# A change to a kernel

A Trainium2 kernel in raw Bass. Each change is traced through the code before it is run; then its result is given, and at the end why.

## The inputs

From the reference program:

~~~python
D_MODEL = 1024
BATCH = 1
SEQ = 128
DEPTH = 2
DEC_BATCH = 1
DEC_SEQ = 256
PAST_LEN = 128
GRID_W = 64
N_EVEN = (DEPTH + 1) // 2
N_ODD = DEPTH // 2
H_RET = 4
RET_DK = 128
RET_DV = 128
RET_W = H_RET * RET_DV
RET_CHUNK = 128
H_DIFF = 4
DIFF_QK = 64
DIFF_V = 128
DIFF_W = H_DIFF * DIFF_V
Q_BLOCK = 128
ROPE_BASE = 10000.0
HY_BANDS = 16
HY_EMB = 1 + 2 * HY_BANDS
HY_FH = 64
HY_DECAY_TARGET = 1e-2
HY_FAST = 0.3
HY_SLOW = 1.5
HY_SHIFT = 0.05
N_EXPERTS = 16
N_GROUPS = 4
TOP_K = 2
D_FF_EXPERT = 512
ALPHA = (2 * DEPTH) ** 0.25
BETA = (8 * DEPTH) ** -0.25
LN_EPS = 1e-5
kernel_name = 'hybrid_retention_diffattn_hyena_moe_diffusion_step'
~~~

The reference program's inputs, by name, type and shape:

~~~text
x_prompt: float32 [1, 128, 1024]
x_sample: float32 [1, 256, 1024]
cache_diff_k: float32 [1, 1, 128, 4, 128]
cache_diff_v: float32 [1, 1, 128, 4, 128]
state_ret_fwd: float32 [1, 1, 4, 128, 128]
state_ret_bwd: float32 [1, 1, 4, 128, 128]
c: float32 [1, 1024]
c_ctx: float32 [1024]
ada_w: float32 [2, 1024, 6144]
ada_b: float32 [2, 6144]
ln_w: float32 [2, 2, 1024]
ln_b: float32 [2, 2, 1024]
ev_w_in: float32 [1, 1024, 3584]
ev_w_out: float32 [1, 1024, 1024]
ret_decay_fwd: float32 [1, 4]
ret_decay_bwd: float32 [1, 4]
ret_gn_w: float32 [1, 512]
diff_lambda: float32 [1, 4, 64]
diff_subln_w: float32 [1, 128]
hy_w_in: float32 [1, 1024, 3072]
hy_conv_w: float32 [1, 3, 3072]
hy_conv_b: float32 [1, 3072]
hy_ffn_w1: float32 [1, 33, 64]
hy_ffn_b1: float32 [1, 64]
hy_ffn_w2: float32 [1, 64, 64]
hy_ffn_b2: float32 [1, 64]
hy_ffn_w3: float32 [1, 64, 2048]
hy_freq: float32 [1, 64]
hy_filter_bias: float32 [1, 1024]
hy_w_out: float32 [1, 1024, 1024]
router_w: float32 [1024, 16]
router_bias: float32 [16]
moe_w_gate: float32 [2, 16, 1024, 512]
moe_w_up: float32 [2, 16, 1024, 512]
moe_w_down: float32 [2, 16, 512, 1024]
~~~

## The kernel

This version passes the check below. Parts that the changes do not touch are left out, as marked.

~~~python
import math
from contextlib import ExitStack
import concourse.bass as bass
from concourse import mybir
import numpy as np
F32 = mybir.dt.float32
I32 = mybir.dt.int32
ACT = mybir.ActivationFunctionType
ALU = mybir.AluOpType
AX = mybir.AxisListType.X
P = 128
D = 1024
KT = D // P
NT = 3
T = NT * P
# ... lines 16 to 21 left out
BLK = 128
MAX_BLOCKS = NE + 2 * T // BLK
HY_T = 24
FH = 64
# ... lines 26 to 50 left out
def constants():
# ... lines 52 to 58 left out
    n_ctx, n_smp = 2 * CTX - 1, 2 * (T - CTX) - 1
# ... lines 60 to 93 left out
    for L in (CTX, T - CTX):
# ... lines 95 to 97 left out
        feats.append(np.concatenate([t, np.cos(ang), -np.sin(ang)], axis=-1).T)
        deltas = np.abs(np.linspace(math.log(1e-2) / 1.5, math.log(1e-2) / 0.3, D, dtype=np.float32)).astype(np.float64)
        wins.append(np.exp(-t * deltas[None, :]) + 0.05)
    feats = np.concatenate(feats, axis=1)
    win = np.concatenate(wins, axis=0)
    return {k: np.ascontiguousarray(v, dtype=np.float32) for k, v in
            dict(c_keep=keep, c_mix=mix, c_dft=dft, c_feat=feats, c_win=win).items()}
def trunk_program(nc, a, out):
    ctx = ExitStack()
    with ctx:
        def sb(name, shape, dt=F32):
            return ctx.enter_context(nc.sbuf_tensor(name, shape, dt))
        def sem(name):
            return ctx.enter_context(nc.semaphore(name))
        ring = sb("ring", [P, RING, CHUNK])
        x = sb("x", [P, NT, D])
        hT = sb("hT", [P, KT, T])
# ... lines 115 to 119 left out
        bank = [ctx.enter_context(nc.psum_tensor(f"bank{i}", [P, 512], F32))[:, :] for i in range(8)]
        slots = nc.dram_tensor("slot_rows", [(MAX_BLOCKS + 2) * BLK, D], F32).ap()
        gates = nc.dram_tensor("gate_rows", [2, 2, 2, D], F32).ap()
        def at(off, *dims, rows=P, src=arena):
            n = math.prod(dims)
            v = src[0:rows, off:off + n]
            if len(dims) == 2:
                return v.rearrange("p (a b) -> p a b", b=dims[1])
            if len(dims) == 3:
                return v.rearrange("p (a b c) -> p a b c", b=dims[1], c=dims[2])
            return v
        top = [0]
        def tiny(*dims, rows=P):
            off = top[0]
            top[0] += math.prod(dims)
            return at(off, *dims, rows=rows, src=small)
# ... lines 136 to 139 left out
        hf = hT[:, :, :].rearrange("p k t -> p (k t)")
# ... lines 141 to 158 left out
        hy_cols = tiny(104)
        ffn_cols = tiny(3, rows=FH)
        ada_bias = at(0, 6 * D, rows=2)
        mod_rows = [at(6144, 6 * D, rows=2), ada_bias]
        cond_rows = at(18432, P, rows=16)
        hy_rows = at(18560, P, rows=104)
        proj = at(0, NT, EV_CHUNKS, 512)
        QR, KR, VR, GR, QD, KD, VD = range(EV_CHUNKS)
        mixc = at(12288, M_N)
        qdT = at(10752, H, T)
        kdT = at(12288, H, T)
# ... lines 170 to 177 left out
        zeros = at(18432, D, rows=BLK)
        decay_bwd = s1[:, 0]
        qrT = at(0, H, T, src=hf)
        krT = at(1536, H, T, src=hf)
        rope_tmp = at(0, 512, src=xf)
        qxi = at(0, 4, H, P, src=xf)
        kz23 = at(2048, 2, 512, src=xf)
        ck_raw = at(2560, 512, src=xf)
        probs = at(0, 2, 2, 384, src=xf)
        adiff = at(1536, 2, 384, src=xf)
        adT = at(2304, 2, 384, src=xf)
        h_tok = at(0, NT, D)
        slot_in = at(3072, D, rows=BLK)
        slot_inT = at(4096, KT, BLK)
        silu_g = at(5120, FT * BLK)
        act_T = at(5632, FT, BLK)
        yT = at(6144, KT, BLK)
        slot_out = at(7168, D, rows=BLK)
        picked = at(8192, NT, 2, D)
# ... lines 197 to 207 stand in the diff
        arg = at(16384, T, rows=FH)
        turns = at(16768, T, rows=FH)
        sinT = at(19072, T, rows=FH)
        w1 = at(9216, FH, rows=EMB)
        w2 = at(9344, FH, rows=FH)
        LN_AT = [(0, 4096), (14336, None), (6144, 10240), (14336, None)]
        R0 = 9000
        def rt(k, *dims):
            return at(R0 + 48 * k, *dims)
        score, sel, selm, eq, oh0, oh1, mask, soff = [rt(k, NT, NE) for k in range(8)]
        hi2, lo2 = rt(8, NT * NG, 2), rt(9, NT * NG, 2)
        m1, m2, gs, pen = [at(R0 + 480 + 12 * k, NT * NG) for k in range(4)]
# ... lines 220 to 235 left out
        ring_full = [sem(f"ring_full{s}") for s in range(RING)]
        const_in, x_in, mix_in, hy_in_s, adab_in = [sem(n) for n in ("const_in", "x_in", "mix_in", "hy_in", "adab_in")]
        mixc_in, ck_in = sem("mixc_in"), sem("ck_in")
        act_chain, dve_chain = sem("act_chain"), sem("dve_chain")
        cond_act, condT_mm, condT_rdy = sem("cond_act"), sem("condT_mm"), sem("condT_ready")
        ada_mm, mod_row, modT_mm, modT_rdy = sem("ada_mm"), sem("mod_row"), sem("modT_mm"), sem("modT_ready")
        gate_out = sem("gate_out")
        xT_mm, hT_act, hT_dve = sem("xT_mm"), sem("hT_act"), sem("hT_dve")
        lg_rdy, tab_act, tab_dve = sem("lg_ready"), sem("tab_act"), sem("tab_dve")
        proj_mm, proj_act, proj_dve = sem("proj_mm"), sem("proj_act"), sem("proj_dve")
        qkT_mm, qkT_act, qkT_dve = sem("qkT_mm"), sem("qkT_act"), sem("qkT_dve")
        rsc_mm, rsc_dve, kz_dve, kv_mm, kv_act, kv_dve = [sem(n) for n in (
            "rsc_mm", "rsc_dve", "kz_dve", "kv_mm", "kv_act", "kv_dve")]
        ret_mm, ret_var, ret_sd, ret_dve = [sem(n) for n in ("ret_mm", "ret_var", "ret_sd", "ret_dve")]
        dsc_mm, dmax, dexp, dcomb, daT_mm, daT, dpv_mm = [sem(n) for n in (
            "dsc_mm", "dmax", "dexp", "dcomb", "daT_mm", "daT", "dpv_mm")]
        att_ss, att_sd, att_dve = sem("att_ss"), sem("att_sd"), sem("att_dve")
        cT_mm, cT_act, cT_dve = sem("cT_mm"), sem("cT_act"), sem("cT_dve")
        mix_mm = [sem("mix_mm0"), sem("mix_mm1")]
# ... lines 255 to 262 stand in the diff
            "row_in", "rowT_mm", "rowT", "gate_mm", "silu", "up_mm", "act", "down_mm", "downT", "back_mm",
            "slot_evac", "slot_stored")} for layer in range(2)]
# ... lines 265 to 271 stand in the diff
        gathered = [sem(f"gathered{t}") for t in range(NT)]
        out_done = sem("out_done")
        idle_set = sem("idle_set")
        router_in = sem("router_in")
        first_in = sem("first_in")
        x_out = sem("x_out")
        OUT_DMAS = 4
        def cols(w, c):
            return w[:, c * 512:(c + 1) * 512].rearrange("(k p) n -> p k n", p=P)
        def chunk_src(n):
            if n < EVIN:
                return cols(a["ada_w"][0], n)
# ... lines 284 to 292 left out
        def used(n):
# ... lines 294 to 301 left out
            if n < HYOUT:
                return hy_mm, 4 * (n - HYIN + 1)
# ... lines 304 to 310 left out
        def expert_weights(sp, layer, e, s):
            for j, name in enumerate(("moe_w_gate", "moe_w_up", "moe_w_down")):
                src = a[name][layer].rearrange("e d f -> (e d) f")
                rows = D if j < 2 else 512
                src = src[bass.ds(e * rows, rows), :].rearrange("(k p) n -> p k n", p=P)
                dst = slot8(s + j) if j < 2 else slot4(s + j)
                sp.dma_start(dst, src).then_inc(ring_full[(s + j) % RING], 16)
        block = ctx.enter_context(nc.Block())
        def counter(eng, name, value):
            reg = eng.alloc_register(name)
            eng.reg_mov(reg, value)
            return reg
        def wait_counted(eng, semaphore, reg, step):
            eng.wait_ge(semaphore, reg)
            eng.reg_add(reg, reg, step)
        def ln_rows(pool, n):
            off = LN_AT[n][0]
            l, s = n // 2, n % 2
            g = at(off, 2, D)
            pool.wait_ge(gate_out, 16 * 4 * (l + 1))
            for group in range(2):
                pool.dma_start(g[:, group, :], gates[l, s, group:group + 1, :].to_broadcast([P, D])).then_inc(lnrow_in, 16)
            pool.dma_start(at(off + 2 * D, D), a["ln_w"][l, s:s + 1, :].to_broadcast([P, D])).then_inc(lnrow_in, 16)
            pool.dma_start(at(off + 3 * D, D), a["ln_b"][l, s:s + 1, :].to_broadcast([P, D])).then_inc(lnrow_in, 16)
        def ln_sum(n, t):
            r = LN_AT[n][1]
            return picked[:, t, 0, :] if r is None else at(r + t * D, D)
        def pool_ln(pool, n):
            b = at(LN_AT[n][0] + 3 * D, D)
            pool.wait_ge(ln_w, NT * n + 1)
            pool.tensor_tensor(x[:, 0, :], ln_sum(n, 0), b, ALU.add).then_inc(x_rdy, 1)
        def pool_gates(pool, l):
            pool.wait_ge(mod_row, 12 * (l + 1))
            for s in range(2):
                for group in range(2):
                    c = 2 * D + 3 * D * s
                    pool.dma_start(gates[l, s, group:group + 1, :], mod_rows[l][group:group + 1, c:c + D]).then_inc(gate_out, 16)
# ... lines 348 to 355 stand in the diff
                for t in range(NT):
                    pool.indirect_dma_start(slots[:, :], bass.IndirectOffsetOnAxis(ap=idx[:, r * NT + t:r * NT + t + 1], axis=0),
                                            h_tok[:, t, :], None).then_inc(scattered, 16)
            pool.wait_ge(scattered, 16 * 6 * (l + 1))
            pool.wait_ge(table_rdy, l + 1)
            blocks = pool.value_load(table[0:1, NE:NE + 1], min_val=NE, max_val=MAX_BLOCKS)
            pool.dma_start(slot_in, slots[BLK:2 * BLK, :]).then_inc(S["row_in"], 16)
            with pool.Fori(1, blocks + 1) as b:
                pool.wait_ge(S["rowT_mm"], b)
                pool.dma_start(slot_in, slots[bass.ds(b * BLK + BLK, BLK), :]).then_inc(S["row_in"], 16)
            pool.wait_ge(S["row_in"], blocks * 16 + 16)
            pool.wait_ge(S["slot_stored"], blocks * 16 + 32)
            pool.wait_ge(S["rowT"], blocks + 1)
            pool.tensor_tensor(idle, wsel[:, 0, 0:1], wsel[:, 0, 0:1], ALU.add).then_inc(idle_set, 1)
            pool.wait_ge(idle_set, l + 1)
            for t in range(NT):
                for r in range(2):
# ... lines 373 to 390 stand in the diff
        def pe_ada(pe, l):
            if l == 0:
                pe.wait_ge(cond_act, 1)
                pe.transpose(bank[7][:, 0:16], cond_rows, ident[0:16, 0:16]).then_inc(condT_mm, 1)
                pe.wait_ge(condT_rdy, 1)
            cT = condT.rearrange("p (g k) -> p k g", g=2)
            for c in range(12):
                n = (ADA0, ADA1)[l] + c
                pe.wait_ge(*full(n))
                if c >= 2:
                    pe.wait_ge(mod_row, 12 * l + c - 1)
# ... lines 402 to 411 left out
        def pe_mod_columns(pe, l, c):
            if c in (4, 5, 10, 11):
                return
            pe.wait_ge(mod_row, 12 * l + c + 1)
# ... lines 416 to 443 left out
        def pe_mixer(pe):
# ... lines 445 to 487 left out
            def scores(u):
                t, h = divmod(u, H)
                if u >= 2:
                    pe.wait_ge(dexp, u - 1)
                for r in range(2):
# ... lines 493 to 496 left out
                    else:
                        pe.matmul(b[:, 0:2 * P], q, kdT[64 * r:64 * r + 64, h, P:T], start=True, stop=True)
# ... lines 499 to 508 left out
            def values(u):
                t, h = divmod(u, H)
# ... lines 511 to 525 left out
            for k in range(KT):
                for t in range(NT):
                    src = proj[:, t, QR if k < 4 else QD, (k % 4) * P:(k % 4 + 1) * P]
                    last = pe.transpose(bank[k][:, t * P:(t + 1) * P], src, ident)
# ... lines 530 to 533 left out
        def pe_output(pe, n0, src, done):
            for half in range(2):
                pe.wait_ge(*full(n0 + half))
                for t in range(NT):
                    for k in range(KT):
                        last = pe.matmul(bank[2 * t + half], src[:, k, t * P:(t + 1) * P], slot8(n0 + half)[:, k, :],
                                         start=k == 0, stop=k == KT - 1)
                    last.then_inc(done, 1)
        def pe_moe(pe, l, first):
# ... lines 543 to 549 left out
                    last = pe.matmul(bank[7][:, t * NE:(t + 1) * NE], hT[:, k, t * P:(t + 1) * P], router_w[:, k, :],
                                     start=k == 0, stop=k == KT - 1)
            last.then_inc(rlog_mm, 1)
            for u in range(6):
                t, half = divmod(u, 2)
                for j in range(4):
                    last = pe.transpose(bank[u][:, j * P:(j + 1) * P], hT[:, 4 * half + j, t * P:(t + 1) * P], ident)
                last.then_inc(htok_mm, 1)
            pe.wait_ge(mask_rdy, l + 1)
            for t in range(NT):
                for s in range(t + 1):
                    pe.matmul(bank[6][:, t * NE:(t + 1) * NE], tri if s == t else ones, mask[:, s, :], start=s == 0, stop=s == t)
# ... lines 562 to 569 stand in the diff
                for k in range(KT):
                    last = pe.transpose(bank[0 if k < 4 else 7][:, k % 4 * BLK:(k % 4 + 1) * BLK], slot_in[:, k * P:(k + 1) * P],
                                        ident[0:BLK, 0:BLK])
                last.then_inc(S["rowT_mm"], 1)
            def block_of_expert(b, s):
                pe.wait_ge(S["rowT"], b + 1)
                for w, bk, done in ((slot8(s), bank[1], "gate_mm"), (slot8(s + 1), bank[2], "up_mm")):
                    for f in range(FT):
                        for k in range(KT):
                            last = pe.matmul(bk[:, f * BLK:(f + 1) * BLK], w[:, k, f * P:(f + 1) * P], slot_inT[:, k, :],
                                             start=k == 0, stop=k == KT - 1)
                    last.then_inc(S[done], 1)
# ... lines 582 to 612 left out
        def pe_hyena(pe):
            pe.wait_ge(dft_in, 16 * 4)
            pe.matmul(bank[7][0:FH, 0:T], w1, feat, start=True, stop=True).then_inc(fmm, 1)
            pe.wait_ge(hT_act, 4 * 3)
            pe.wait_ge(hT_dve, 4 * 3)
            for c in range(HY_T):
                n = HYIN + c // 4
                pe.wait_ge(*full(n))
                if c >= 3:
                    pe.wait_ge(hy_dve, c - 2)
                if c == 3:
                    pe.wait_ge(fsin, 1)
                    pe.matmul(bank[7][0:FH, 0:T], w2, sinT, start=True, stop=True).then_inc(fmm, 1)
                for k in range(KT):
                    last = pe.matmul(bank[c % 3][:, 0:T], slot8(n)[:, k, (c % 4) * P:(c % 4 + 1) * P], hT[:, k, :],
                                     start=k == 0, stop=k == KT - 1)
# ... lines 629 to 672 stand in the diff
                    for i in range(4):
                        comp, m = divmod(i, 2)
                        o = 256 + (comp * 2 + m) * 256
                        last = pe.matmul(b[:, P:T], spec[:, comp, 1 + m, js], dft[:, o:o + 256], start=i == 0, stop=i == 3)
# ... lines 677 to 682 stand in the diff
                last_dft[0] = pe.matmul(o, dft[:, comp * P:(comp + 1) * P], src[:, 0, :], start=True, stop=True)
                return
            for t in range(2):
                off = 256 + (comp * 2 + t) * 256 + (m - 1) * P
                last_dft[0] = pe.matmul(o, dft[:, off:off + P], src[:, 1 + t, :], start=t == 0, stop=t == 1)
        KZ = [(proj[:, 1, KD, :], 0), (proj[:, 2, KD, :], 0), (kz23[:, 0, :], 1), (kz23[:, 1, :], 2)]
        MIX_DMAS = 3
        ZERO_STEP = 6
        ZERO_DMAS = (MAX_BLOCKS + 2) // ZERO_STEP
        CONST_ALL = 16 * 6
        def chain(eng, s, count):
            def link(ins):
                count[0] += 1
                ins.then_inc(s, 1)
                eng.wait_ge(s, count[0])
            return link
        def filter_sine(act, i):
            act.wait_ge(farg, i + 1)
            act.activation(sinT, arg, ACT.Sin).then_inc(fsin, 1)
        def hy_dst(c):
            return x0T[:, c, :] if c < 8 else ufT[:, c - 8, :] if c < 16 else vT[:, c % 2, :]
# ... lines 704 to 706 left out
        def act_modulate(act, m):
            scale, shift = mod_cols(m)
            act.wait_ge(modT_rdy, m // 2 + 1)
            for k in range(0, KT, 2):
                act.wait_ge(xT_mm, KT * m + k + 1)
                for g, ts in enumerate((slice(0, P), slice(P, T))):
                    last = act.activation(hT[:, k, ts], bank[3 + k % 4][:, ts], ACT.Identity, bias=shift(k, g), scale=scale(k, g))
                last.then_inc(hT_act, 1)
        def dve_modulate(dve, m):
            scale, shift = mod_cols(m)
            for k in range(1, KT, 2):
                dve.wait_ge(xT_mm, KT * m + k + 1)
                for g, ts in enumerate((slice(0, P), slice(P, T))):
                    last = dve.tensor_scalar(hT[:, k, ts], bank[3 + k % 4][:, ts], scale(k, g), shift(k, g), ALU.mult, ALU.add)
                last.then_inc(hT_dve, 1)
        def act_ln(act, n):
            if n == 1:
                act_ada(act, 0)
                act_ada(act, 1)
            if n % 2:
                for t in range(NT):
                    act.wait_ge(gathered[t], 32 * (n // 2 + 1))
                    act.activation(ln_sum(n, t), ln_sum(n, t), ACT.Copy, scale=wsel[:, 0, t:t + 1]).then_inc(ln_first, 1)
            if n == 1:
                act_ada(act, 2)
            for t in range(NT):
                if n == 1 and t == 2:
                    act_ada(act, 3)
                act.wait_ge(ln_var, NT * n + t + 1)
                act.activation(sd[:, t:t + 1], mv[:, t, 1:2], ACT.Sqrt, bias=eps_col, scale=1.0).then_inc(ln_sd, 1)
            for t in range(NT):
# ... lines 738 to 745 stand in the diff
            def total(t):
                r = ln_sum(n, t)
                gt = g[:, 0 if t == 0 else 1, :]
                if n % 2 == 0:
                    done = mix_mm[n // 2]
                    dve.wait_ge(done, NT + t + 1)
                    for half in range(2):
                        hs = slice(half * 512, half * 512 + 512)
                        last = dve.tensor_tensor(r[:, hs], bank[2 * t + half], gt[:, hs], ALU.mult)
                    last.then_inc(ln_in, 1)
                else:
                    dve.wait_ge(gathered[t], 32 * (n // 2 + 1))
# ... lines 758 to 778 left out
                dve.wait_ge(x_again, 32)
            total(0)
            total(1)
            inverse(0)
            total(2)
            inverse(1)
            weigh(0)
            inverse(2)
            weigh(1)
            weigh(2)
        def act_moe(act, l):
# ... lines 790 to 798 stand in the diff
            def store_before(b):
                act.wait_ge(S["slot_stored"], b * 16 + 16)
                act.wait_ge(S["back_mm"], b + 1)
                for half in range(2):
                    act.activation(slot_out[:, half * 512:half * 512 + 512], bank[5 + half][0:BLK, :], ACT.Copy).then_inc(S["slot_evac"], 1)
                act.wait_ge(S["slot_evac"], b * 2 + 2)
                act.dma_start(slots[bass.ds(b * BLK, BLK), :], slot_out).then_inc(S["slot_stored"], 16)
            with act.Fori(0, blocks) as b:
                act.wait_ge(S["gate_mm"], b + 1)
                act.activation(silu_g, bank[1][:, 0:FT * BLK], ACT.Silu).then_inc(S["silu"], 1)
                store_before(b)
                for half in range(2):
                    act.wait_ge(S["down_mm"], b * 2 + half + 1)
                    act.activation(yT[:, 4 * half:4 * half + 4, :].rearrange("p k s -> p (k s)"), bank[3 + half][:, 0:4 * BLK],
                                   ACT.Copy).then_inc(S["downT"], 1)
            if l == 0:
                act.wait_ge(S["rowT"], blocks + 1)
                act.dma_start(ada_bias, a["ada_b"][1:2, :].to_broadcast([2, 6 * D])).then_inc(adab_in, 16)
            store_before(blocks)
        def dve_moe(dve, link, l):
            S = MS[l]
            dve.wait_ge(rscore, l + 1)
# ... lines 821 to 830 left out
            def first_max(o, src, key, n):
                link(dve.tensor_reduce(rmx, src, AX, ALU.max))
                mb = rmx.rearrange("p (t o) -> p t o", o=1).to_broadcast([P, NT, n])
                link(dve.tensor_tensor(o, src, mb, ALU.is_equal))
# ... lines 835 to 841 left out
            link(dve.tensor_tensor(selm.rearrange("p t (g q) -> p (t g) q", q=4), s4,
                                   pen.rearrange("p (g o) -> p g o", o=1).to_broadcast([P, NT * NG, 4]), ALU.add))
            key = keep[:, K_KEYE:K_KEYE + NE]
            first_max(oh0, selm, key, NE)
            link(dve.scalar_tensor_tensor(selm, oh0, -BIG, selm, ALU.mult, ALU.add))
            first_max(oh1, selm, key, NE)
            dve.tensor_tensor(mask, oh0, oh1, ALU.add).then_inc(mask_rdy, 1)
            for r, oh in enumerate((oh0, oh1)):
                link(dve.tensor_tensor(eq, oh, score, ALU.mult))
                link(dve.tensor_reduce(wsel[:, r, :], eq, AX, ALU.add))
            link(dve.tensor_tensor(wsel[:, 2, :], wsel[:, 0, :], wsel[:, 1, :], ALU.add))
# ... lines 853 to 861 stand in the diff
            for m in range(2, T // BLK):
                link(dve.scalar_tensor_tensor(nblk[:, 0, :], tot, float(m * BLK), nblk[:, 0, :], ALU.is_gt, ALU.add))
            cur, nxt = 0, 1
            for step in (1, 2, 4, 8):
                dve.tensor_copy(nblk[:, nxt, 0:step], nblk[:, cur, 0:step])
                link(dve.tensor_tensor(nblk[:, nxt, step:NE], nblk[:, cur, step:NE], nblk[:, cur, 0:NE - step], ALU.add))
                cur, nxt = nxt, cur
            dve.memset(base[:, 0:1], 0.0)
            link(dve.tensor_copy(base[:, 1:NE + 1], nblk[:, cur, :]))
            dve.tensor_copy(table[0:1, :], base[0:1, :]).then_inc(table_rdy, 1)
            b3 = base[:, 0:NE].rearrange("p (o e) -> p o e", o=1).to_broadcast([P, NT, NE])
# ... lines 873 to 883 left out
            dve.wait_ge(S["rowT_mm"], 1)
            dve.tensor_copy(flat[:, 0:half], bank[0][:, 0:half])
            dve.tensor_copy(flat[:, half:], bank[7][:, 0:half]).then_inc(S["rowT"], 1)
            with dve.Fori(0, blocks) as b:
                dve.wait_ge(S["up_mm"], b + 1)
                dve.wait_ge(S["silu"], b + 1)
                dve.tensor_tensor(act_T.rearrange("p f s -> p (f s)"), silu_g, bank[2][:, 0:FT * BLK], ALU.mult).then_inc(S["act"], 1)
                dve.wait_ge(S["rowT_mm"], b + 2)
                dve.tensor_copy(flat[:, 0:half], bank[0][:, 0:half])
                dve.tensor_copy(flat[:, half:], bank[7][:, 0:half]).then_inc(S["rowT"], 1)
        def dve_ada(dve, link, l):
# ... lines 895 to 901 stand in the diff
                dve.wait_ge(ada_mm, 12 * l + c + 1)
                cs = slice(c * 512, c * 512 + 512)
                dve.tensor_tensor(mod_rows[l][:, cs], bank[c % 2][0:2, :], ada_bias[:, cs], ALU.add).then_inc(mod_row, 1)
            dve.wait_ge(modT_mm, 8 * (l + 1))
            cols2 = bank[2][:, 0:96].rearrange("p (c g) -> p c g", g=2)
            for s in range(2):
                dve.tensor_copy(modT[:, 24 * s:24 * s + 8, :], cols2[:, 24 * s:24 * s + 8, :])
# ... lines 909 to 916 stand in the diff
                             (cond_rows[8:16, :], a["c"][0].rearrange("(k p) -> k p", p=P)), (keep[:, :], a["c_keep"])):
                sp.dma_start(dst, src).then_inc(first_in, 16)
            sp.dma_start(ada_bias, a["ada_b"][0:1, :].to_broadcast([2, 6 * D])).then_inc(first_in, 16)
            def load(n):
                if n >= RING:
                    before = n - RING
                    if MOE0 <= before < ADA1:
                        expert_through(0, (before - MOE0) // 3)
                    else:
                        sp.wait_ge(*used(before))
                sp.dma_start(slot8(n), chunk_src(n)).then_inc(ring_full[n % RING], 16)
# ... lines 928 to 952 left out
        def gpsimd_program(pool):
# ... lines 954 to 963 left out
            rows = slots.rearrange("(b r) n -> r b n", r=BLK)
            for b in range(0, MAX_BLOCKS + 2, ZERO_STEP):
                pool.dma_start(rows[:, b:b + ZERO_STEP, :],
                               zeros.rearrange("p (o n) -> p o n", o=1).to_broadcast([BLK, ZERO_STEP, D])).then_inc(zeroed, 16)
# ... lines 968 to 980 left out
            pool.wait_ge(cT_mm, KT)
            pool.wait_ge(out_done, 16 * 4)
            ln_rows(pool, 0)
            pool_ln(pool, 0)
            ln_rows(pool, 1)
            pool_moe(pool, 0)
            pool_ln(pool, 1)
            pool.wait_ge(x_rdy, 2 * NT)
            pool.dma_start(dft, a["c_dft"]).then_inc(dft_in, 16)
            pool.dma_start(feat, a["c_feat"]).then_inc(dft_in, 16)
            pool_gates(pool, 1)
# ... lines 992 to 1000 stand in the diff
            pool.wait_ge(x_rdy, 9)
            ln_rows(pool, 3)
            pool_moe(pool, 1)
            pool_ln(pool, 3)
        @block.tensor
        def tensor_program(pe):
            pe.wait_ge(first_in, 16 * 4)
            pe_ada(pe, 0)
            pe.wait_ge(hy_in_s, 16 * 5)
            pe.transpose(bank[7][:, 128:232], hy_rows, ident[0:104, 0:104]).then_inc(hyc_mm, 1)
            pe.wait_ge(x_in, 32)
# ... lines 1012 to 1024 left out
        def scalar_program(act):
# ... lines 1026 to 1037 left out
            for dst, src in one_dma:
                act.dma_start(dst, src).then_inc(const_in, 16)
# ... lines 1040 to 1061 left out
            for c in range(EV_CHUNKS):
                for t in range(1 if c in ROPED else NT):
                    act.wait_ge(proj_mm, NT * c + t + 1)
                    act.activation(proj[:, t, c, :], bank[3 * (c % 2) + t], ACT.Silu if c == GR else ACT.Copy).then_inc(proj_act, 1)
            for u in range(0, 17, 2):
                act.wait_ge(qkT_mm, u + 1)
                if u < 16:
                    act.activation(QKT[u // 4][1][:, u % 4, :], bank[u % 8][:, 0:T], ACT.Copy).then_inc(qkT_act, 1)
                else:
                    act.activation(ckT.rearrange("p h t -> p (h t)"), bank[0], ACT.Copy).then_inc(qkT_act, 1)
            for s in range(2):
                act.wait_ge(kv_mm, s + 1)
                act.wait_ge(zeroed, 16 * ZERO_DMAS)
                act.activation(s_out[:, s].rearrange("p h e -> p (h e)"), bank[3 + s], ACT.Copy).then_inc(kv_act, 1)
# ... lines 1076 to 1090 left out
            for u in range(12):
# ... lines 1092 to 1097 left out
                act.activation(adT[:, u % 2, 0:n], bank[4][:, 0:n], ACT.Copy).then_inc(daT, 1)
# ... lines 1099 to 1101 left out
            for k in range(0, KT, 2):
                act.wait_ge(cT_mm, k + 1)
                act.activation(hT[:, k, :], bank[k][:, 0:T], ACT.Copy).then_inc(cT_act, 1)
# ... lines 1105 to 1110 left out
            for c in range(HY_T):
                if c == 3:
                    filter_sine(act, 1)
                act.wait_ge(hy_mm, c + 1)
                if c == 0:
                    act.wait_ge(hyc, 1)
                if c >= 18:
                    act.wait_ge(hy_dve, c - 1)
                act.activation(hy_dst(c), bank[c % 3][:, 0:T], ACT.Identity, bias=hy_cols[:, 72 + c:73 + c],
                               scale=hy_cols[:, 24 + c:25 + c]).then_inc(hy_act, 1)
            for half in range(2):
                for t in range(NT):
                    act.wait_ge(ut_mm, NT * half + t + 1)
                    act.activation(u_tok[:, t, :], bank[4 + t], ACT.Copy).then_inc(ut_act, 1)
                for m in range(NT):
                    for comp in range(2):
                        act.wait_ge(sp_mm, 2 * (NT * half + m) + comp + 1)
                        act.activation(spec[:, comp, m, :], bank[2 + comp], ACT.Copy, scale=keep[:, K_WF + m:K_WF + m + 1]).then_inc(sp_act, 1)
# ... lines 1129 to 1133 left out
        def vector_program(dve):
# ... lines 1135 to 1140 left out
            dve.tensor_copy(hy_cols, bank[7][:, 128:232]).then_inc(hyc, 1)
# ... lines 1142 to 1156 left out
            lm = at(0, 2, 64, src=xf)
# ... lines 1158 to 1160 left out
            dve.tensor_tensor(lg, lgt[:, 3, :], is0, ALU.subtract).then_inc(lg_rdy, 1)
            dve.wait_ge(tab_act, 3)
            link(dve.scalar_tensor_tensor(lam[:, 0:1], lam[:, 3:4], -LAM_INIT, lam[:, 2:3], ALU.add, ALU.subtract))
# ... lines 1164 to 1169 left out
            for c in ROPED:
                heads, cc, ss, w = (H, M_RC, M_RS, 128) if c in (QR, KR) else (2 * H, M_DC, M_DS, 64)
                q = w // 4
                for t in (1, 2):
                    dve.wait_ge(proj_mm, NT * c + t + 1)
                    src, dst = bank[3 * (c % 2) + t], proj[:, t, c, :]
                    cos = mixc[:, cc + (t - 1) * w:cc + t * w].rearrange("p (o n) -> p o n", o=1).to_broadcast([P, heads, w])
                    dve.tensor_tensor(rope_tmp.rearrange("p (h n) -> p h n", n=w), src.rearrange("p (h n) -> p h n", n=w), cos, ALU.mult)
                    s5 = src.rearrange("p (h a two q) -> p h a two q", a=2, two=2, q=q)
# ... lines 1179 to 1186 left out
            for u in range(1, 16, 2):
                dve.wait_ge(qkT_mm, u + 1)
                dve.tensor_copy(QKT[u // 4][1][:, u % 4, :], bank[u % 8][:, 0:T]).then_inc(qkT_dve, 1)
# ... lines 1190 to 1208 left out
            for t in range(NT):
# ... lines 1210 to 1219 left out
                for h in range(H):
                    last = dve.tensor_scalar(proj[:, t, QR, h * P:(h + 1) * P], b[:, h * P:(h + 1) * P], hmv[:, t, h, 0:1],
                                             hrs[:, t, h:h + 1], ALU.subtract, ALU.mult)
# ... lines 1223 to 1258 left out
            for t in range(NT):
                dve.wait_ge(att_sd, t + 1)
                link(dve.reciprocal(hrs[:, t, :], hsd_[:, t, :]))
                for h in range(H):
                    hs = slice(h * P, (h + 1) * P)
                    last = dve.scalar_tensor_tensor(proj[:, t, QD, hs], bank[5 + t][:, hs], hrs[:, t, h:h + 1], subln, ALU.mult, ALU.mult)
                last.then_inc(att_dve, 1)
            for k in range(1, KT, 2):
                dve.wait_ge(cT_mm, k + 1)
                dve.tensor_copy(hT[:, k, :], bank[k][:, 0:T]).then_inc(cT_dve, 1)
# ... lines 1269 to 1275 left out
            def filter_argument(i):
# ... lines 1277 to 1279 left out
                link(dve.tensor_scalar(arg, bank[7][0:FH, 0:T], ffn_cols[:, 1 + i:2 + i], ffn_cols[:, 0:1], ALU.add, ALU.mult))
                link(dve.tensor_scalar(turns, arg, 1 / (2 * math.pi), ROUND, ALU.mult, ALU.add))
                link(dve.tensor_scalar(turns, turns, ROUND, None, ALU.subtract))
# ... lines 1283 to 1285 left out
            filter_argument(0)
            for c in range(HY_T):
                if c == 3:
                    filter_argument(1)
                dve.wait_ge(hy_act, c + 1)
                d, s = hy_dst(c), bank[c % 3]
                w0, w2_ = hy_cols[:, c:c + 1], hy_cols[:, 48 + c:49 + c]
                dve.scalar_tensor_tensor(d[:, 1:CTX], s[:, 0:CTX - 1], w0, d[:, 1:CTX], ALU.mult, ALU.add)
                link(dve.scalar_tensor_tensor(d[:, CTX + 1:T], s[:, CTX:T - 1], w0, d[:, CTX + 1:T], ALU.mult, ALU.add))
                dve.scalar_tensor_tensor(d[:, 0:CTX - 1], s[:, 1:CTX], w2_, d[:, 0:CTX - 1], ALU.mult, ALU.add)
                last = dve.scalar_tensor_tensor(d[:, CTX:T - 1], s[:, CTX + 1:T], w2_, d[:, CTX:T - 1], ALU.mult, ALU.add)
                if c >= 16:
# ... lines 1298 to 1335 stand in the diff
            dve_modulate(dve, 3)
            dve_moe(dve, link, 1)
            dve_ln(dve, link, 3)
_INS = ['x_prompt', 'x_sample', 'cache_diff_k', 'cache_diff_v', 'state_ret_fwd', 'state_ret_bwd', 'c', 'c_ctx',
        'ada_w', 'ada_b', 'ln_w', 'ln_b', 'ev_w_in', 'ev_w_out', 'ret_decay_fwd', 'ret_decay_bwd', 'ret_gn_w',
        'diff_lambda', 'diff_subln_w', 'hy_w_in', 'hy_conv_w', 'hy_conv_b', 'hy_ffn_w1', 'hy_ffn_b1', 'hy_ffn_w2',
        'hy_ffn_b2', 'hy_ffn_w3', 'hy_freq', 'hy_filter_bias', 'hy_w_out', 'router_w', 'router_bias',
        'moe_w_gate', 'moe_w_up', 'moe_w_down']
_OUTS = [(1, 128, 1024), (1, 256, 1024), (1, 1, 128, 4, 128), (1, 1, 128, 4, 128), (1, 1, 4, 128, 128), (1, 1, 4, 128, 128)]
def kernel(**inputs):
    import concourse.bacc as _bacc
# ... lines 1347 to 1349 left out
    for name, value in [(n, inputs[n]) for n in _INS] + list(constants().items()):
        v = np.ascontiguousarray(value)
# ... lines 1352 to 1357 left out
~~~

## The check

Each version is built for the chip and then run in the instruction-level simulator with its race detector on. The run must end, and the outputs must be finite and agree with the reference within bounds. A version can fail by a data race, a semaphore race, a deadlock, NaN or inf, wrong values, a read of memory that it has not written, or a refusal by the build. The simulator fills memory that was never written with NaN and refuses most reads of bytes that still belong to an earlier tile.

## Change 1, to the kernel above

~~~diff
--- before.py
+++ after.py
@@ -197,11 +197,11 @@
         x0T = at(0, KT, T)
         ufT = at(3072, KT, T)
         u_tok = at(6144, NT, 512)
-        win = at(7680, NT, 512)
+        win = [at(7680, NT, 512), at(0, NT, 512, src=hf)]
         hsd = at(9216, 2, NT, 512)
         spec = at(12288, 2, NT, 512)
         prod = at(15360, 4, 512)
-        w3 = at(15360, 2, 512, rows=FH)
+        w3 = [at(12288, 2, 512, rows=FH), at(1536, 2, 512, rows=FH, src=hf)]
         vT = at(15360, 2, T)
         dft = at(17408, DFT_N)
         feat = at(18688, T, rows=EMB)
@@ -255,8 +255,7 @@
         ln_in, ln_var, ln_sd, ln_rstd, ln_nrm, ln_w, x_rdy = [sem(n) for n in (
             "ln_in", "ln_var", "ln_sd", "ln_rstd", "ln_nrm", "ln_w", "x_ready")]
         x_again = sem("x_again")
-        rlog_mm, rscore, htok_mm, htok_act, htok_dve = [sem(n) for n in (
-            "rlog_mm", "rscore", "htok_mm", "htok_act", "htok_dve")]
+        rlog_mm, rscore, htok_mm, htok_act = [sem(n) for n in ("rlog_mm", "rscore", "htok_mm", "htok_act")]
         mask_rdy, pos_mm, table_rdy, idx_rdy, zero_rdy, zeroed, scattered, ln_first = [sem(n) for n in (
             "mask_ready", "pos_mm", "table_ready", "idx_ready", "zero_ready", "zeroed", "scattered", "rows_scaled")]
         MS = [{n: sem(f"{n}_{layer}") for n in (
@@ -265,7 +264,8 @@
         fmm, farg, fsin = sem("filter_mm"), sem("filter_arg"), sem("filter_sin")
         hyc_mm, hyc = sem("hycols_mm"), sem("hycols")
         hy_mm, hy_act, hy_dve = sem("hy_mm"), sem("hy_act"), sem("hy_dve")
-        w3_in, win_in, dft_in = sem("w3_in"), sem("win_in"), sem("dft_in")
+        taps_in = [sem("taps_in0"), sem("taps_in1")]
+        dft_in = sem("dft_in")
         tap_mm, tap_dve, sp_mm, sp_act, ut_mm, ut_act, us_mm, us_dve, inv_mm, inv_dve = [sem(n) for n in (
             "tap_mm", "tap_dve", "spec_mm", "spec_act", "ut_mm", "ut_act", "us_mm", "us_dve", "inv_mm", "inv_dve")]
         lnrow_in = sem("lnrow_in")
@@ -348,8 +348,7 @@
         def pool_moe(pool, l):
             S = MS[l]
             pool.wait_ge(idx_rdy, 2 * (l + 1))
-            pool.wait_ge(htok_act, 3 * (l + 1))
-            pool.wait_ge(htok_dve, 3 * (l + 1))
+            pool.wait_ge(htok_act, 6 * (l + 1))
             if l == 0:
                 pool.wait_ge(zeroed, 16 * ZERO_DMAS)
             for r in range(2):
@@ -373,18 +372,17 @@
                     pool.indirect_dma_start(picked[:, t, r, :], None, slots[:, :],
                                             bass.IndirectOffsetOnAxis(ap=idx[:, r * NT + t:r * NT + t + 1], axis=0)).then_inc(gathered[t], 16)
         def hy_half_loads(pool, half):
-            if half:
-                pool.wait_ge(us_dve, 3)
             for k in range(2):
-                pool.dma_start(w3[:, k, :], a["hy_ffn_w3"][0][:, k * D + half * 512:k * D + half * 512 + 512]).then_inc(w3_in, 16)
-            pool.dma_start(win, a["c_win"][:, half * 512:half * 512 + 512].rearrange("(t p) n -> p t n", p=P)).then_inc(win_in, 16)
+                pool.dma_start(w3[half][:, k, :], a["hy_ffn_w3"][0][:, k * D + half * 512:k * D + half * 512 + 512]).then_inc(taps_in[half], 16)
+            pool.dma_start(win[half], a["c_win"][:, half * 512:half * 512 + 512].rearrange("(t p) n -> p t n", p=P)).then_inc(taps_in[half], 16)
         ROPED = (QR, KR, QD, KD)
         def act_proj_count(c):
             return sum(1 if k in ROPED else NT for k in range(c + 1))
         def dve_proj_count(c):
             return sum(2 if k in ROPED else 0 for k in range(c + 1))
+        SCALAR_CHUNKS = 8
         def bias_by_matmul(l, c):
-            return l == 1 and c < 6
+            return l == 1 and c < SCALAR_CHUNKS
         def act_ada(act, c):
             act.wait_ge(ada_mm, 12 + c + 1)
             act.activation(mod_rows[1][:, c * 512:(c + 1) * 512], bank[c % 2][0:2, :], ACT.Copy).then_inc(mod_row, 1)
@@ -562,8 +560,7 @@
             for s in range(NT):
                 last = pe.matmul(bank[6][:, NT * NE:(NT + 1) * NE], ones, mask[:, s, :], start=s == 0, stop=s == NT - 1)
             last.then_inc(pos_mm, 1)
-            pe.wait_ge(htok_act, 3 * (l + 1))
-            pe.wait_ge(htok_dve, 3 * (l + 1))
+            pe.wait_ge(htok_act, 6 * (l + 1))
             pe.wait_ge(table_rdy, l + 1)
             def rows_to_channels():
                 wait_counted(pe, S["row_in"], rows_due, 16)
@@ -629,44 +626,57 @@
                 last.then_inc(hy_mm, 1)
             pe.wait_ge(hy_dve, HY_T)
             pe.wait_ge(fsin, 2)
-            for half in range(2):
-                pe.wait_ge(w3_in, 32 * (half + 1))
+            def taps(u):
+                pe.wait_ge(taps_in[u // NT], 16 * 3)
+                for semaphore, value in tap_banks_read[u]:
+                    pe.wait_ge(semaphore, value)
+                for r in range(2):
+                    last = pe.matmul(bank[tap_bank(u) + r], sinT[:, u % NT * P:(u % NT + 1) * P], w3[u // NT][:, r, :],
+                                     start=True, stop=True)
+                last.then_inc(tap_mm, 1)
+            tap_banks_read = [[], [], [(tap_dve, 1)], [(us_dve, 2)], [(us_dve, 3), (inv_dve, 4)], [(tap_dve, 4)]]
+            def input_to_tokens(half):
+                if half:
+                    pe.wait_ge(ut_act, NT)
                 for t in range(NT):
-                    u = NT * half + t
-                    if u >= 1:
-                        pe.wait_ge(tap_dve, u)
-                    for r in range(2):
-                        last = pe.matmul(bank[r], sinT[:, t * P:(t + 1) * P], w3[:, r, :], start=True, stop=True)
-                    last.then_inc(tap_mm, 1)
-                for t in range(NT):
-                    if half:
-                        pe.wait_ge(inv_dve, 4)
                     for j in range(4):
                         last = pe.transpose(bank[4 + t][:, j * P:(j + 1) * P], ufT[:, 4 * half + j, t * P:(t + 1) * P], ident)
                     last.then_inc(ut_mm, 1)
+            taps(0)
+            taps(1)
+            input_to_tokens(0)
+            taps(2)
+            for half in range(2):
+                if half:
+                    taps(NT + 1)
+                    taps(NT + 2)
                 pe.wait_ge(tap_dve, NT * (half + 1))
                 for m in range(NT):
                     u = NT * half + m
-                    if u >= 1:
-                        pe.wait_ge(sp_act, 2 * u)
                     for comp in range(2):
+                        if u >= 1:
+                            pe.wait_ge(sp_act, 2 * (u - 1) + comp + 1)
                         pe_dft(pe, bank[2 + comp], hsd[:, comp], m, comp)
                         last_dft[0].then_inc(sp_mm, 1)
                 pe.wait_ge(ut_act, NT * (half + 1))
-                pe.wait_ge(sp_act, 2 * NT * (half + 1))
                 for m in range(NT):
                     u = NT * half + m
-                    if m >= 1:
-                        pe.wait_ge(us_dve, u)
+                    if m == 1:
+                        pe.wait_ge(sp_act, 2 * NT * (half + 1))
+                    if m == 2:
+                        pe.wait_ge(us_dve, u - 1)
                     for comp in range(2):
-                        pe_dft(pe, bank[comp], u_tok, m, comp)
+                        pe_dft(pe, bank[us_bank(m) + comp], u_tok, m, comp)
                     last_dft[0].then_inc(us_mm, 1)
+                if half == 0:
+                    input_to_tokens(1)
+                    taps(NT)
                 pe.wait_ge(us_dve, NT * (half + 1))
                 for j in range(4):
                     u = 4 * half + j
                     if u >= 2:
                         pe.wait_ge(inv_dve, u - 1)
-                    b = bank[2 + u % 2]
+                    b = bank[inv_bank(u)]
                     js = slice(j * P, (j + 1) * P)
                     pe.matmul(b[:, 0:P], spec[:, 0, 0, js], dft[:, 0:P], start=True, stop=False)
                     pe.matmul(b[:, 0:P], spec[:, 1, 0, js], dft[:, P:2 * P], start=False, stop=True)
@@ -677,6 +687,12 @@
                     last.then_inc(inv_mm, 1)
             pe.wait_ge(inv_dve, KT)
             pe_output(pe, HYOUT, x0T, mix_mm[1])
+        def tap_bank(u):
+            return 2 * (u % 2)
+        def us_bank(m):
+            return 2 * (m % 2)
+        def inv_bank(u):
+            return 0 if u % 2 else 7
         last_dft = [None]
         def pe_dft(pe, o, src, m, comp):
             if m == 0:
@@ -738,8 +754,8 @@
                 act.wait_ge(ln_rstd, NT * n + t + 1)
                 act.activation(ln_sum(n, t), ln_sum(n, t), ACT.Identity, bias=nmr[:, t:t + 1], scale=rstd[:, t:t + 1]).then_inc(ln_nrm, 1)
             if n == 1:
-                act_ada(act, 4)
-                act_ada(act, 5)
+                for c in range(4, SCALAR_CHUNKS):
+                    act_ada(act, c)
         def dve_ln(dve, link, n):
             off = LN_AT[n][0]
             g, w, b = at(off, 2, D), at(off + 2 * D, D), at(off + 3 * D, D)
@@ -790,9 +806,9 @@
             S = MS[l]
             act.wait_ge(rlog_mm, l + 1)
             act.activation(score.rearrange("p t e -> p (t e)"), bank[7][:, 0:NT * NE], ACT.Sigmoid).then_inc(rscore, 1)
-            for u in range(0, 6, 2):
+            for u in range(6):
                 act.wait_ge(htok_mm, 6 * l + u + 1)
-                act.activation(h_tok[:, u // 2, 0:512], bank[u], ACT.Copy).then_inc(htok_act, 1)
+                act.activation(h_tok[:, u // 2, (u % 2) * 512:(u % 2) * 512 + 512], bank[u], ACT.Copy).then_inc(htok_act, 1)
             act.wait_ge(table_rdy, l + 1)
             act.sem_inc(S["slot_stored"], 16)
             blocks = act.value_load(table[0:1, NE:NE + 1], min_val=NE, max_val=MAX_BLOCKS)
@@ -853,9 +869,6 @@
             link(dve.reciprocal(wsel[:, 2, :], wsel[:, 2, :]))
             for r in range(2):
                 link(dve.tensor_tensor(wsel[:, r, :], wsel[:, r, :], wsel[:, 2, :], ALU.mult))
-            for u in range(1, 6, 2):
-                dve.wait_ge(htok_mm, 6 * l + u + 1)
-                dve.tensor_copy(h_tok[:, u // 2, 512:1024], bank[u]).then_inc(htok_dve, 1)
             dve.wait_ge(pos_mm, l + 1)
             tot = bank[6][:, NT * NE:(NT + 1) * NE]
             link(dve.tensor_scalar(nblk[:, 0, :], tot, float(BLK), 1.0, ALU.is_gt, ALU.add))
@@ -895,7 +908,7 @@
             dve.wait_ge(first_in, 16 * 4)
             if l == 1:
                 dve.wait_ge(adab_in, 16)
-                dve.wait_ge(mod_row, 12 + 6)
+                dve.wait_ge(mod_row, 12 + SCALAR_CHUNKS)
             for c in range(12):
                 if bias_by_matmul(l, c):
                     continue
@@ -909,8 +922,6 @@
                 last = dve.tensor_scalar(modT[:, 24 * s + 8:24 * s + 16, :], cols2[:, 24 * s + 8:24 * s + 16, :], 1.0, None, ALU.add)
             last.then_inc(modT_rdy, 1)
             dve.wait_ge(modT_rdy, l + 1)
-        def prod_tap(t):
-            return prod[:, 2 + t % 2, :]
         @block.sync
         def _(sp):
             for dst, src in ((cond_rows[0:8, :], a["c_ctx"].rearrange("(k p) -> k p", p=P)),
@@ -992,9 +1003,9 @@
             pool.wait_ge(gate_out, 16 * 8)
             pool.dma_start(w1, a["hy_ffn_w1"][0]).then_inc(dft_in, 16)
             pool.dma_start(w2, a["hy_ffn_w2"][0]).then_inc(dft_in, 16)
-            pool.wait_ge(hy_dve, HY_T)
-            for half in range(2):
-                hy_half_loads(pool, half)
+            hy_half_loads(pool, 0)
+            pool.wait_ge(hy_mm, HY_T)
+            hy_half_loads(pool, 1)
             pool.wait_ge(inv_mm, KT)
             ln_rows(pool, 2)
             pool_ln(pool, 2)
@@ -1298,38 +1309,45 @@
                     link(last)
                     last = dve.tensor_tensor(ufT[:, c - 16, :], ufT[:, c - 16, :], d, ALU.mult)
                 last.then_inc(hy_dve, 1)
+            def window_taps(u):
+                half, t = divmod(u, NT)
+                dve.wait_ge(taps_in[half], 16 * 3)
+                dve.wait_ge(tap_mm, u + 1)
+                if u == NT:
+                    dve.wait_ge(sp_mm, 2 * NT)
+                f, b, tmp = hsd[:, 0, t, :], hsd[:, 1, t, :], prod[:, 2 + t % 2, :]
+                dve.tensor_tensor(tmp, bank[tap_bank(u)], win[half][:, t, :], ALU.mult)
+                link(dve.tensor_tensor(b, bank[tap_bank(u) + 1], win[half][:, t, :], ALU.mult))
+                if t < 2:
+                    link(dve.memset(b[0:1, :], 0.0))
+                link(dve.tensor_tensor(f, tmp, b, ALU.add))
+                dve.tensor_tensor(b, tmp, b, ALU.subtract).then_inc(tap_dve, 1)
+            for u in range(NT):
+                window_taps(u)
             for half in range(2):
-                dve.wait_ge(win_in, 16 * (half + 1))
-                for t in range(NT):
-                    u = NT * half + t
-                    dve.wait_ge(tap_mm, u + 1)
-                    if half and t == 0:
-                        dve.wait_ge(sp_mm, 2 * NT)
-                    f, b = hsd[:, 0, t, :], hsd[:, 1, t, :]
-                    tmp = prod_tap(t)
-                    dve.tensor_tensor(tmp, bank[0], win[:, t, :], ALU.mult)
-                    link(dve.tensor_tensor(b, bank[1], win[:, t, :], ALU.mult))
-                    if t < 2:
-                        link(dve.memset(b[0:1, :], 0.0))
-                    link(dve.tensor_tensor(f, tmp, b, ALU.add))
-                    dve.tensor_tensor(b, tmp, b, ALU.subtract).then_inc(tap_dve, 1)
+                if half:
+                    window_taps(NT + 1)
+                    window_taps(NT + 2)
                 for m in range(NT):
                     u = NT * half + m
                     dve.wait_ge(us_mm, u + 1)
+                    ur, us = bank[us_bank(m)], bank[us_bank(m) + 1]
                     hr, hs = spec[:, 0, m, :], spec[:, 1, m, :]
                     if m == 0:
                         dve.wait_ge(sp_act, 2 * NT * (half + 1))
-                    dve.tensor_tensor(prod[:, 0, :], bank[0], hr, ALU.mult)
-                    dve.tensor_tensor(prod[:, 1, :], bank[1], hs, ALU.mult)
-                    dve.tensor_tensor(prod[:, 2, :], bank[0], hs, ALU.mult)
-                    link(dve.tensor_tensor(prod[:, 3, :], bank[1], hr, ALU.mult))
+                    dve.tensor_tensor(prod[:, 0, :], ur, hr, ALU.mult)
+                    dve.tensor_tensor(prod[:, 1, :], us, hs, ALU.mult)
+                    dve.tensor_tensor(prod[:, 2, :], ur, hs, ALU.mult)
+                    link(dve.tensor_tensor(prod[:, 3, :], us, hr, ALU.mult))
                     dve.tensor_tensor(hr, prod[:, 0, :], prod[:, 1, :], ALU.subtract)
                     dve.tensor_tensor(hs, prod[:, 2, :], prod[:, 3, :], ALU.add).then_inc(us_dve, 1)
                     dve.wait_ge(us_dve, u + 1)
+                if half == 0:
+                    window_taps(NT)
                 for j in range(4):
                     k = 4 * half + j
                     dve.wait_ge(inv_mm, k + 1)
-                    link(dve.scalar_tensor_tensor(ufT[:, k, :], ufT[:, k, :], hy_cols[:, 96 + k:97 + k], bank[2 + k % 2][:, 0:T],
+                    link(dve.scalar_tensor_tensor(ufT[:, k, :], ufT[:, k, :], hy_cols[:, 96 + k:97 + k], bank[inv_bank(k)][:, 0:T],
                                                   ALU.mult, ALU.add))
                     dve.tensor_tensor(x0T[:, k, :], x0T[:, k, :], ufT[:, k, :], ALU.mult).then_inc(inv_dve, 1)
             dve_ln(dve, link, 2)
~~~

### Trace

1. The hunks, in order.
 - `win` and `w3` become two-element lists. Half 0 lies in the arena at 7680..9216 and 12288..13312. Half 1 lies in `hf` at 0..1536 and 1536..2560.
 - `htok_dve`, `w3_in` and `win_in` go; `taps_in[0]` and `taps_in[1]` come (net one semaphore fewer).
 - `pool_moe` and `pe_moe` wait `htok_act` 6*(l+1).
 - `hy_half_loads` drops its `us_dve` wait.
 - `SCALAR_CHUNKS = 8` replaces 6 in `bias_by_matmul`, `act_ln` and `dve_ada`.
 - `pe_hyena` is reordered, with new banks from `tap_bank`, `us_bank` and `inv_bank`.
 - `act_moe` evacuates six banks instead of three; `dve_moe` evacuates none.
 - `prod_tap` goes.
 - Pool loads half 0 early and half 1 after `hy_mm` 24.
 - The DVE taps become `window_taps`, with matching bank names.

2. Half 0 loads early: who still owns those bytes? `picked` is 8192..14336, so `picked[:, 0, 0]` (8192..9216) meets `win[0]`, and `picked[:, 2, 0]` (12288..13312) is exactly `w3[0]`. Both are `ln_sum(1, t)`. Before the load, Pool has passed `pool.wait_ge(x_rdy, 2 * NT)`, the last additions of LN 1. `slot_out` (7168..8192) was covered by `slot_stored` at `blocks * 16 + 32`. The router scratch from 9000 was finished before the gathers. `mod_rows[1]` ends at 6144. `w1` at 9216 loads at this same point over `picked` too. The printed owners are finished.

3. Does `w3[0]` collide with `spec` (12288..15360)? ACT writes `spec` after `sp_mm` 1. PE issues taps(0), taps(1) and taps(2) first, then waits `tap_dve` 3, which DVE gives only after `tap_mm` 3. All readers of `w3[0]` are done. The old place at 15360 shared bytes with `vT`, hence the old `hy_dve` wait; the new place does not touch `vT`, so that reason is gone.

4. Half 1 goes into `hT`. Its readers in this phase are the 24 projections, and the last matmul of each increments `hy_mm`; Pool waits 24. The Trainium skill's TensorE page has matmuls complete in program order, so 24 covers all reads. `hT` is next written by the modulates of m=3, which need `x` after LN 2, behind `inv_mm` 8. DVE's reads of `win[1]` and PE's reads of `w3[1]` come before that. Size: 1536 + 1024 = 2560 of 3072 words, in range.

5. `taps_in[half]` takes two `w3` DMAs and one `win` DMA, 48 in all. Both waiters ask for 16 * 3, the full total, each half on its own semaphore. No partial count can satisfy them.

6. `htok`: ACT copies u = 0..5 from banks 0..5 to `h_tok[:, u // 2, (u % 2) * 512 ...]`, so u=5 lands at t=2, 512..1024. The count is 6 at l=0 and 12 at l=1, equal to both waits. DVE loses its `htok_mm` wait; `pos_mm` follows the transposes on PE. DVE reads bank 6 meanwhile, a different bank. Rows-to-channels on banks 0 and 7 waits `htok_act`, after ACT's sigmoid and copies. ACT's copies wait on nothing from DVE, so there is no cycle. The new ACT half overwrites LN 0's `g` and `w` rows at l=0; their readers precede `x_rdy` 3, which feeds the transposes. At l=1 it overwrites `x0T`, whose readers fed `mix_mm`.

7. Ada chunks 6 and 7: `bias_by_matmul` now makes PE add the bias, ACT evacuates c=4..7 and increments `mod_row` to 20, and DVE skips c<8 and waits `12 + SCALAR_CHUNKS` = 20 before c=8. PE's wait for chunk c is `mod_row` 12 + c - 1, so c=8 needs 19 and alternation on banks 0/1 holds. Could DVE wait here before giving ACT its LN values? The old code asked for 18, including chunks 4 and 5 that ACT gives only after LN 1 is normalised, so `dve_ada` stands after LN 1. The bias matmul lines are left out; the predicate is shared by the printed sides.

8. Hyena banks, half 0. taps(0) uses 0,1 and taps(1) uses 2,3, after `hy_dve` 24. taps(2) reuses 0,1 after `tap_dve` 1; the bank reads precede that increment through a `link`. Spectrum uses 2,3: m=0 after `tap_dve` 3, then u=1 waits `sp_act` 1 for bank 2 and 2 for bank 3, the exact evacuations. `us` m=0 uses 0,1, free since `tap_dve` 3; m=1 uses 2,3 after `sp_act` 6; m=2 uses 0,1 after `us_dve` 1.

9. Turn of the halves. `input_to_tokens(1)` writes 4..6 after `ut_act` 3 and reads `ufT[4..7]`, untouched by half 0's inverse. taps(3) uses 2,3 after `us_dve` 2, their last reader being m=1. The inverse uses 7,0,7,0 after `us_dve` 3; u=2 waits `inv_dve` 1. taps(4) uses 0,1 with `us_dve` 3 and `inv_dve` 4: bank 0 from the inverse, bank 1 from m=2. taps(5) uses 2,3 after `tap_dve` 4.

10. Half 1. Spectrum u=3 waits `tap_dve` 6 and `sp_act` 5, 6. `us` u=5 waits `us_dve` 4. Inverse u=4 waits `inv_dve` 3, and u=7 waits 6. `pe_output` waits `inv_dve` 8. `u_tok` is rewritten by ACT after `ut_mm` 4, behind the half 0 `us` matmuls on PE. `spec` is rewritten after `sp_mm` 7, behind all half 0 inverses.

11. DVE scratch. Is `prod[2]` rewritten under a pending reader? `window_taps(3)` follows `wait_ge(us_dve, 3)`. `window_taps(5)` ends with an unlinked subtract, but the next `prod` write waits `us_mm` 4, which PE gives after `tap_dve` 6. `hsd` for half 1 starts after `sp_mm` 6. At the first tap, `prod[2]` covers `arg`; PE had `fsin` 2 before `tap_mm` 1.

12. Deadlock walk at the turn: PE taps(3) needs `us_dve` 2 and `taps_in[1]`. DVE gives 2 and 3, then waits `tap_mm` 4, then `inv_mm` 1..4. PE gives those, then waits `inv_dve` 4 before taps(4). DVE finishes j=3 before `window_taps(4)`. ACT's ut copies and spectrum copies follow PE's order. Pool's half 1 load needs only `hy_mm` 24, and PE's first wait, `dft_in` 64, is met before that. No cycle.

13. Names: `tap_banks_read` is assigned before the first `taps` call, and the bank helpers are defined before the engine programs. The riskiest new access is half 1's DMA into `hT`, closed by `pool.wait_ge(hy_mm, HY_T)`; next is `w3[0]` under `picked`, closed by `x_rdy` 6. No printed line leaves a fault open; the forecast is a pass.

Verdict before the run: it passes the check (chance of passing: 88 in 100).

### Result

The version passed the check.

## Why change 1 passed

A near version failed with a semaphore race:

~~~text
SemaphoreRace: DVE (I-4490) waits for semaphore $213 win_in >= 16, which can be met by Pool (I-535) (incremented it to 16) and also by Pool (I-539) (incremented it to 32): on hardware the wait may pass after either.
~~~

From that version to this one:

~~~diff
--- before.py
+++ after.py
@@ -265,5 +265,6 @@
         hyc_mm, hyc = sem("hycols_mm"), sem("hycols")
         hy_mm, hy_act, hy_dve = sem("hy_mm"), sem("hy_act"), sem("hy_dve")
-        w3_in, win_in, dft_in = sem("w3_in"), sem("win_in"), sem("dft_in")
+        taps_in = [sem("taps_in0"), sem("taps_in1")]
+        dft_in = sem("dft_in")
         tap_mm, tap_dve, sp_mm, sp_act, ut_mm, ut_act, us_mm, us_dve, inv_mm, inv_dve = [sem(n) for n in (
             "tap_mm", "tap_dve", "spec_mm", "spec_act", "ut_mm", "ut_act", "us_mm", "us_dve", "inv_mm", "inv_dve")]
@@ -373,6 +374,6 @@
         def hy_half_loads(pool, half):
             for k in range(2):
-                pool.dma_start(w3[half][:, k, :], a["hy_ffn_w3"][0][:, k * D + half * 512:k * D + half * 512 + 512]).then_inc(w3_in, 16)
-            pool.dma_start(win[half], a["c_win"][:, half * 512:half * 512 + 512].rearrange("(t p) n -> p t n", p=P)).then_inc(win_in, 16)
+                pool.dma_start(w3[half][:, k, :], a["hy_ffn_w3"][0][:, k * D + half * 512:k * D + half * 512 + 512]).then_inc(taps_in[half], 16)
+            pool.dma_start(win[half], a["c_win"][:, half * 512:half * 512 + 512].rearrange("(t p) n -> p t n", p=P)).then_inc(taps_in[half], 16)
         ROPED = (QR, KR, QD, KD)
         def act_proj_count(c):
@@ -627,5 +628,5 @@
             pe.wait_ge(fsin, 2)
             def taps(u):
-                pe.wait_ge(w3_in, 32 * (u // NT + 1))
+                pe.wait_ge(taps_in[u // NT], 16 * 3)
                 for semaphore, value in tap_banks_read[u]:
                     pe.wait_ge(semaphore, value)
@@ -1311,5 +1312,5 @@
             def window_taps(u):
                 half, t = divmod(u, NT)
-                dve.wait_ge(win_in, 16 * (half + 1))
+                dve.wait_ge(taps_in[half], 16 * 3)
                 dve.wait_ge(tap_mm, u + 1)
                 if u == NT:
~~~

The fragile place is the load of half 1. The starting kernel held it behind `pool.wait_ge(us_dve, 3)`, and DVE reaches `us_dve` 3 only after its `win_in >= 16` wait. The change drops that line. Between the halves Pool now waits only `pool.wait_ge(hy_mm, HY_T)`, which shows neither that half 0 has landed nor that DVE's wait has passed.

The near version has this early load with one `win_in` for both halves. Its message says DVE's `win_in >= 16` can be met by I-535 (to 16) and by I-539 (to 32): likely the `win[0]` and `win[1]` loads. That rule, one wait with two possible increments, comes from the message. The Trainium skill's DMA page agrees for the chip: with two DMAs in flight on one semaphore, a wait can pass before the first has landed. `w3_in` had the same shape, though the message does not name it.

This version uses `taps_in[half]`. Each semaphore gets two `w3` DMAs and one `win` DMA, 48 in all, and both waiters ask for `16 * 3`, its full total. No partial count and no load of the other half can satisfy them.

The bytes are safe too: half 1 lies in `hT`, whose last projection matmul is counted by `hy_mm` 24, and `w3[0]` lies under `picked`, released by `x_rdy` 6.

The trace in hindsight. The forecast was right. Step 5 decided it: 16 * 3 = 48 is each semaphore's whole total, and each half has its own. It did not tie this to the `us_dve` wait that step 1 lists as dropped, but its reason closes the risk. Step 7 rests partly on left-out lines: the bias matmul itself, and the inference that "`dve_ada` stands after LN 1". Step 2 claims only the printed owners of the bytes. The pass settles both doubts for the simulator: the count 12 + 8 = 20 is met without deadlock, and no hidden owner of the early-loaded bytes raced. It settles nothing about the chip.

To carry over. When a change moves a DMA earlier by dropping a wait, check whether that wait also kept two loads on one semaphore apart; if so, and nothing else orders the later load's increments after the wait or after the increments it counts, restore such an order or let each wait ask for its semaphore's full total, for example by giving each load group its own semaphore.
